# A change to a kernel

A Trainium2 kernel in raw Bass. Each change is traced through the code before it is run; then its result is given, and at the end why.

## The inputs

From the reference program:

~~~python
D_MODEL = 1024
BATCH = 1
SEQ = 512
DEPTH = 1
SSM_EXPAND = 2
SSM_D_INNER = SSM_EXPAND * D_MODEL
SSM_HEAD_DIM = 64
SSM_N_HEADS = SSM_D_INNER // SSM_HEAD_DIM
SSM_N_GROUPS = 4
SSM_D_STATE = 128
SSM_CONV = 4
SSM_CHUNK = 128
SSM_CONV_DIM = SSM_D_INNER + 2 * SSM_N_GROUPS * SSM_D_STATE
ATT_HEAD_DIM = 128
ATT_HEADS_PER_GROUP = 4
ATT_PATTERNS = ((128, 1), (512, 4), (2048, 16))
ATT_N_HEADS = ATT_HEADS_PER_GROUP * len(ATT_PATTERNS)
ATT_QKV_DIM = 3 * ATT_N_HEADS * ATT_HEAD_DIM
ATT_OUT_DIM = ATT_HEADS_PER_GROUP * ATT_HEAD_DIM
ATT_BLOCK = 128
ROPE_THETA = 10000.0
N_BRANCH = 2
D_FF = -(-8 * D_MODEL // (3 * 256)) * 256
IN_PROJ_SIZES = (SSM_D_INNER, SSM_CONV_DIM, SSM_N_HEADS, ATT_QKV_DIM, N_BRANCH * D_MODEL)
IN_PROJ_DIM = sum(IN_PROJ_SIZES)
EPS = 1e-6
DEPTH_2 = 2
N_A_LAYERS = DEPTH_2 // 2
N_B_LAYERS = DEPTH_2 - N_A_LAYERS
A_HEADS = 8
A_HEAD_DIM = D_MODEL // A_HEADS // 2
B_HEADS = 16
B_HEAD_DIM = D_MODEL // B_HEADS
D_FF_2 = 2816
def setup_inputs(seed=0):
    out = dict(first_inputs(seed))
    for name, value in second_inputs(seed + 1).items():
        if name != "x":
            out[name + "_2"] = value
    return out
def setup_inputs(seed=0):
    import zlib
    import numpy as np
    out = dict(_drawn_inputs(seed))
    spreads = {}
    factors = {'b_gate': 8.0,
     'conv_b': 3.439,
     'a_lam_q1_2': 3.432,
     'a_lam_k1_2': 2.911,
     'b_f_2': 21.8,
     'b_norm_pre_2': 4.758}
    for name, (base, spread) in spreads.items():
        noise = np.random.default_rng([zlib.crc32(name.encode()), seed]).standard_normal(out[name].shape)
        drawn = base * np.exp(spread * noise) if base else spread * noise
        out[name] = __import__('jax').numpy.asarray(drawn.astype(out[name].dtype))
    for name, factor in factors.items():
        out[name] = (out[name] * factor).astype(out[name].dtype)
    return out
~~~

## The kernel

This version passes the check below. Parts that the changes do not touch are left out, as marked.

~~~python
import math
from contextlib import ExitStack
import numpy as np
import concourse.bass as bass
from concourse import mybir
F32 = mybir.dt.float32
F32R = mybir.dt.float32r
BF16 = mybir.dt.bfloat16
ACT = mybir.ActivationFunctionType
ALU = mybir.AluOpType
AX = mybir.AxisListType
P = 128
S = 512
NB = S // P
D = 1024
# ... lines 16 to 22 stand in the diff
EPS, SUB_EPS = 1e-6, 1e-5
NEG = -1e30
DI, HD, NG, NS, KCONV = 2048, 64, 4, 128, 4
NH = DI // HD
HG = NH // NG
GW = DI // NG
# ... lines 29 to 33 left out
DFF = 2816
FT = DFF // P
FP = DFF // PANEL
H2 = 8
PAIRS = 4
# ... lines 39 to 50 left out
K512, K1024, K2816 = ((SLAB,) * (k // P // SLAB) for k in (GW, D, DFF))
STREAM = [("C", 2, K1024), ("B", 2, K1024), ("dt", 1, K1024), (("xs", 0), 2, K1024)]
for _g in range(NG):
    STREAM.append((("z", _g), 2, K1024))
    if _g:
        STREAM.append((("so", _g - 1), 4, K512))
    if _g < NG - 1:
        STREAM.append((("xs", _g + 1), 2, K1024))
def QKV1(j):
    if j == 0:
        return [("v1", 0, gi) for gi in range(AG)] + [(n, 0, gi) for gi in range(AG) for n in ("q1", "k1")]
# ... lines 62 to 71 stand in the diff
for _k, _n, _c in STREAM:
    PAN[_k], SLB[_k], SPLIT[_k], NPAN[_k] = _p, _s, _c, _n
    _p += _n
    _s += _n * len(_c)
SLABS = _s
TWINS = {(a, 0): b for a, b in (("C", ("C", 1)), ("ffn1", ("ffn1", 1)), (("q2", 0), (("k2", 0), 0)), ("awo", ("awo", 1)),
                                (("fin", 0), (("fin", 0), 1)), (("k3", 0), ("f", 0)), ("bwo", ("bwo", 1)), (("fin", 1), (("fin", 1), 1)))}
SECOND = {b: a for a, b in TWINS.items()}
def slab_no(key, panel, k):
    if (key, panel) in TWINS:
        return SLB[key] + 2 * k
    if (key, panel) in SECOND:
        return SLB[SECOND[key, panel][0]] + 2 * k + 1
    return SLB[key] + panel * len(SPLIT[key]) + k
def slab_end(key, panel):
    return slab_no(key, panel, len(SPLIT[key]) - 1) + 1
# ... lines 88 to 93 left out
for _g in range(NG):
# ... lines 95 to 97 left out
    if _g == 0:
        SCAN += [("mm", _z, 0, 0, 1), ("xt", 0), ("mm", _z, 0, 1, 2), ("xt", 1), ("sil", ("xs", 0), 1), half(_z, 0, 1), ("xt", 2), ("G", 0)] + _gates[0] + [("D", 0)]
        SCAN += [half(_z, 1, 0), ("xt", 3), ("A", 0), ("D", 1)] + _gates[1] + [half(_z, 1, 1)] + _gates[2] + [("A", 1)] + _gates[3]
        SCAN += [half(_xs, 0, 0), ("D", 2), ("Bp", 0), half(_xs, 0, 1), ("A", 2), ("N", 0), ("D", 3), ("Bp", 1)]
# ... lines 102 to 105 left out
    SCAN += _gates[0] + [half(_z, 1, 0), ("xt", _u + 2), ("Cp", _u - 1)] + _gates[1] + [("A", _u), ("D", _u), half(_z, 1, 1), ("xt", _u + 3)]
    SCAN += _gates[2] + _gates[3] + [("mm", _so, 0), ("A", _u + 1), ("D", _u + 1), ("epi", _so, 0), ("mm", _so, 1), ("Bp", _u), ("epi", _so, 1)]
    SCAN += [("mm", _so, 2), ("N", _u), ("A", _u + 2), ("D", _u + 2), ("epi", _so, 2), ("mm", _so, 3), ("Bp", _u + 1), ("epi", _so, 3)]
# ... lines 109 to 139 left out
for _j in range(2):
    slots = 0
    for _u in range(8 * _j, 8 * _j + 8):
        if _u:
            ATT1.append(("X", _u - 1))
        ATT1.append(("S", _u))
        ATT1 += _epis
        _epis = []
        for _part in ("T", "V", None):
            for t in _fill[_j][len(_fill[_j]) * slots // 24:len(_fill[_j]) * (slots + 1) // 24]:
                ATT1.append(t)
                if t[3] == len(K1024) - 1:
                    _epis.append(("epi", t[1], t[2]))
            slots += 1
            if _part:
                ATT1.append((_part, _u))
# ... lines 156 to 158 left out
ATT1.insert(len(ATT1) - 1, ("X", 15))
# ... lines 160 to 171 left out
for _u in range(16):
    _n = -(-nblk(_u % 4) // 4)
    TB.append(TB[-1] + _n)
    TA.append(TA[-1] + (_n + 1) // 2)
    TV.append(TV[-1] + _n // 2)
def wide(n):
    return 2 * (n // NB) + max(n % NB - 2, 0)
def order2(names):
    project = "awo" if names[0] == "q2" else "bwo"
# ... lines 181 to 194 stand in the diff
            if u < 30:
                out.append(("S", u + 2))
            out += [("W", u - 1)] * (u > 0 and names[0] != "q3")
            if u % NB == 2 and u > NB and names[0] == "q2":
                out.append(("Z", (u - 5) // NB))
            if u > 24:
                out.append(("L", u - 25))
            if u < 31:
                out.append(("D", u + 1))
            out += late
            late = []
            done = (u - 5) // NB
            if u % NB == 1 and u > NB and names[0] == "q2":
                out.append(("Y", done))
# ... lines 209 to 218 stand in the diff
            if u in range(24, 31):
                out.append(("O", u - 24))
    return out + [("W", 31)] + [("Y", 7), ("Z", 7)] * (names[0] == "q2") + [("X", 7), ("O", 7), ("L", 7)]
WEIGHTS = ["w_in", "w_ssm_out", "w_att_out", "w_mix_out", "w_ffn_gate", "w_ffn_up", "w_ffn_down", "a_w_qkv_2", "a_w_o_2", "w_kvf_2",
           "b_w_q_2", "b_w_o_2", "ffn_w_in_2_0", "ffn_w_in_2_1", "ffn_w_out_2_0", "ffn_w_out_2_1"]
def build(nc, I, out):
    ctx = ExitStack()
    with ctx:
        def sem(n):
# ... lines 228 to 241 left out
        raw = [r.put(f"raw{i}", [P, SLAB, PANEL]) for i in range(RAW)]
        whi = [r.put(f"whi{i}", [P, SLAB, PANEL], F32R) for i in range(SPL)]
        wlo = [r.put(f"wlo{i}", [P, SLAB, PANEL], F32R) for i in range(SPL)]
# ... lines 245 to 254 left out
        rstd_bc = r.put("rstd_bc", [P, S])
# ... lines 256 to 344 left out
        q2 = [r.put(f"q2_{j}", [P, 2, S]) for j in range(2)]
        k2 = [r.put(f"k2_{j}", [P, 2, S]) for j in range(2)]
        v2 = [r.put(f"v2_{j}", [P, NB, PANEL]) for j in range(2)]
# ... lines 348 to 364 left out
        w_loaded = [sem(f"w_loaded{n}") for n in range(RAW)]
        slab_go, w_high, slab_split = sem("slab_go"), sem("w_high"), sem("slab_split")
        slab_done = sem("slab_done")
        first_half_done = sem("first_half_done")
        evicted = sem("evicted")
# ... lines 370 to 408 left out
        W = {n: I[n].rearrange("(c p) n -> p c n", p=P) for n in WEIGHTS}
        xT = I["xT"]
        N_FIRST, N_CONST = 3, 9
        def wait(eng, s, v):
            if not isinstance(v, int) or v > 0:
                eng.wait_ge(s, v)
        def source(key, panel, i):
# ... lines 416 to 421 stand in the diff
                return W["w_in"], 0, first + flat, PANEL
            if name == "dt":
                return W["w_in"], 0, DI + XBC, NH
            if name in ("q1", "k1", "v1"):
                part = ("q1", "k1", "v1").index(name)
                return W["w_in"], 0, QKV0 + part * AH * AG * ADIM + (key[2] * AH + 2 * a) * ADIM, PANEL
            if name == "gates":
                return W["w_in"], 0, GATE0 + twin[0] * D + twin[1], PANEL
            if name == "so":
                return W["w_ssm_out"], 4 * a, flat, PANEL
            if name == "ffn1":
                return W[("w_ffn_gate", "w_ffn_up")[twin[0]]], 0, twin[1], PANEL
# ... lines 434 to 448 stand in the diff
            b = 2 * ((PAN[key] + panel) % 2)
            return PS[:, b:b + 2, :].rearrange("p b (t n) -> p (b t) n", n=PANEL)
        def place(key, panel, k, i):
            return slab_no(key, panel, k) if isinstance(i, int) else SLB[key] + panel * len(SPLIT[key]) + k
        TOKEN_MAJOR = ("z", "v1", "v2", "v3")
        block = ctx.enter_context(nc.Block())
        @block.sync
        def _(sp):
            def load_x(n):
                sp.dma_start(XT[:, 2 * n:2 * n + 2, :], xT.rearrange("(c p) t -> p c t", p=P)[:, 2 * n:2 * n + 2, :]).then_inc(x_in[n], 16)
            def fetch_slab(key, panel, k, i):
                w, c0, col, n = source(key, panel, i)
                c0, chunks = c0 + sum(SPLIT[key][:k]), SPLIT[key][k]
# ... lines 462 to 468 stand in the diff
            for k in range(len(K1024)):
                load_x(k)
                fetch_slab("C", 0, k, 0)
                fetch_slab("C", 1, k, 0)
            for key, n, _ in STREAM:
# ... lines 474 to 476 left out
                if (key, 0) in TWINS:
                    twin = TWINS[key, 0]
                    for k in range(len(SPLIT[key]) if key != "C" else 0):
# ... lines 480 to 485 left out
                else:
                    with sp.Fori(first // 2, n // 2) as i:
                        fetch(key, 0, i)
                        fetch(key, 1, i)
            for c in range(DC):
                sp.wait_ge(res_ready, 4 * DC + c + 1)
                sp.dma_start(out[c * P:(c + 1) * P, :], XT[:, c, :]).then_inc(stored, 16)
            sp.wait_ge(stored, 16 * DC)
        @block.gpsimd
        def _(pool):
            def split(s, i):
                slot, raw_slot = s % SPL, s % RAW
                wait(pool, w_loaded[raw_slot], 16 * (s // RAW + i + 1))
                wait(pool, slab_done, s + RAW * i - SPL + 1)
                pool.sem_inc(slab_go, 1)
                nc.gpsimd.tensor_scalar(whi[slot][:], raw[raw_slot][:], 1.0, 1.0, ALU.mult, ALU.mult).then_inc(w_high, 1)
                wait(pool, w_high, s + RAW * i + 1)
                nc.gpsimd.tensor_tensor(wlo[slot][:], raw[raw_slot][:], whi[slot][:].bitcast(F32), ALU.subtract).then_inc(slab_split, 1)
            for s in range(RAW):
                split(s, 0)
            with pool.Fori(0, SLABS // RAW - 1) as i:
                for s in range(RAW):
                    split(RAW + s, i)
            for s in range(SLABS // RAW * RAW, SLABS):
                split(s, 0)
        @block.tensor
        def _(pe):
            def operand(key):
                name = key if isinstance(key, str) else key[0]
                return {"so": (yT_hi, yT_lo), "ao": (o1_hi, o1_lo), "mix": (mix_hi, mix_lo), "down1": (hid_hi, hid_lo),
                        "fout": (hid_hi, hid_lo), "q3": (opB_hi, opB_lo)}.get(name, (opA_hi, opA_lo))
            FIRST_USE = {"C": (op_ready, 0), "ffn1": (op_ready, 8), ("q2", 0): (op_ready, 16), "awo": (op_ready, 24),
                         ("fin", 0): (op_ready, 32), ("k3", 0): (op_ready, 40), ("q3", 0): (op_ready, 48), "bwo": (op_ready, 56),
                         ("fin", 1): (op_ready, 64), "mix": (mix_ready, 0), "down1": (hid_ready, 0),
                         ("fout", 0): (hid_ready, FT), ("fout", 1): (hid_ready, 2 * FT)}
            def chunk(key, panel, s, c, k, total, gate=None):
                hi, lo = operand(key)
                wh, wl = whi[s % SPL], wlo[s % SPL]
                name = key if isinstance(key, str) else key[0]
                if name in TOKEN_MAJOR:
                    for t in range(NB):
                        xh, xl = hi[:, k, t * P:(t + 1) * P], lo[:, k, t * P:(t + 1) * P]
                        for n, (a, b) in enumerate(((xh, wh), (xl, wh), (xh, wl))):
# ... lines 529 to 531 left out
                if gate is not None:
                    pe.wait_ge(op_hi, gate)
                    for m in range(2):
                        ah, al = wh[:, c, m * P:(m + 1) * P], wl[:, c, m * P:(m + 1) * P]
                        nc.tensor.matmul(psum_fm(key, panel, m), ah, hi[:, k, :], start=k == 0, stop=False)
                        nc.tensor.matmul(psum_fm(key, panel, m), al, hi[:, k, :], start=False, stop=False)
                    pe.wait_ge(op_ready, gate)
# ... lines 539 to 545 stand in the diff
                return last
            def twin_mm(key, norm):
                a, b = (key, 0), TWINS[key, 0]
                wait(pe, evicted, 2 * (PAN[a[0]] + 1) - 2)
                wait(pe, evicted, 2 * PAN[key])
                total = sum(SPLIT[key])
                base = FIRST_USE[key][1]
                order = [(t, c) for c in range(total - 2) for t in (a, b)] + [(a, total - 2), (a, total - 1), (b, total - 2), (b, total - 1)]
                for t, c in order:
                    s = slab_no(*t, c // SLAB)
                    if c % SLAB == 0:
                        pe.wait_ge(slab_split, s + 1)
                    last = chunk(*t, s, c % SLAB, c, total, base + c + 1 if t == a else None)
                    if c % SLAB == SLAB - 1:
                        last.then_inc(slab_done, 1)
# ... lines 561 to 564 left out
            def slab(key, panel, k, i=0):
                name = key if isinstance(key, str) else key[0]
                hi, lo = operand(key)
                p = PAN[key] + panel
                nk = len(SPLIT[key])
                s = place(key, panel, k, i)
                if k == 0:
                    wait(pe, evicted, 2 * (p + 2 * i) - 2)
# ... lines 573 to 577 left out
                wh, wl = whi[s % SPL], wlo[s % SPL]
                c0 = sum(SPLIT[key][:k])
                total = sum(SPLIT[key])
                for c in range(SPLIT[key][k]):
                    gate = None
                    if panel == 0 and key in FIRST_USE:
# ... lines 584 to 586 left out
                        else:
                            pe.wait_ge(ready, base + c0 + c + 1)
                    last = chunk(key, panel, s, c, c0 + c, total, gate)
                last.then_inc(slab_done, 1)
# ... lines 591 to 594 left out
            def last_panel(key):
# ... lines 596 to 600 left out
                if first == 0:
                    wait(pe, evicted, 2 * (PAN[key] + panel) - 2)
                for m in range(2):
                    for k in range(first, nk):
# ... lines 605 to 613 left out
                        if m == 1:
                            last.then_inc(slab_done, 1)
                    if m == 0:
                        last.then_inc(first_half_done, 1)
            def sum_squares(k):
                if k == 0:
                    pe.wait_ge(first_in, 16 * N_FIRST)
                if k in NEXT:
                    pe.wait_ge(next_sum, NEXT.index(k) + 1)
# ... lines 623 to 633 left out
            def keep_warm(n, bank=0):
                for _ in range(n):
                    nc.tensor.matmul(AUX[:, bank, :], ident_bf[:], mask1[:, 0:S], start=True, stop=True)
# ... lines 637 to 677 left out
            def narrow_transposes(key, rows, width):
                pe.wait_ge(evicted, 2 * (PAN[key] + 1))
# ... lines 680 to 756 left out
            for tok in ATT1:
# ... lines 758 to 764 left out
                j, hh = h // 2, h % 2
                W1, W0 = w1(qb)
                q0 = qb * P
                if kind == "S":
# ... lines 769 to 773 left out
                    for bank, gi, k0, width, m0 in ((0, 1, 0, W1, S - W1), (1, 2, 0, W1, 2 * S - W1), (2, 0, q0 + P - W0, W0, 2 * S + 2 * P - W0)):
                        nc.tensor.matmul(AUX[:, bank, 0:width], q1[j][:, 2 * gi + hh, q0:q0 + P], k1[j][:, 2 * gi + hh, k0:k0 + width],
                                         start=True, stop=False)
                        last = nc.tensor.matmul(AUX[:, bank, 0:width], ident_bf[:], mask1[:, m0:m0 + width], start=False, stop=True)
# ... lines 778 to 786 left out
                elif kind == "V":
                    pe.wait_ge(pT1_act, TA[u + 1])
                    wait(pe, pT1_dve, TV[u + 1])
                    if qb == 0 and hh == 0:
                        pe.wait_ge(evicted, 2 * (PAN[("v1", j, AG - 1)] + 1))
                    blocks = [(1, b) for b in range(qb + 1)] + [(2, b) for b in range(qb + 1)] + [(0, b) for b in range(max(qb - 1, 0), qb + 1)]
                    for n, (gi, b) in enumerate(blocks):
                        last = nc.tensor.matmul(AUX[:, 2, 0:P], probT[:, n, :], v1[j][:, b, gi * PANEL + hh * P:gi * PANEL + (hh + 1) * P],
                                                start=n == 0, stop=n == len(blocks) - 1)
                    last.then_inc(pv1_done, 1)
                elif kind == "X":
# ... lines 798 to 806 left out
                panel_mm("down1", n)
            last_panel("down1")
            branch_norm(2)
            def attention(names, fox):
                u_base = 32 * fox
                def scores(u):
# ... lines 813 to 820 stand in the diff
                    for e in range(2):
                        rows = slice(64 * e, 64 * e + 64)
                        last = nc.tensor.matmul(AUX[:, e, 0:width], q2[j % 2][rows, hh, q0:q0 + P], k2[j % 2][rows, hh, 0:width],
                                                start=True, stop=True)
                    for e in range(2 * fox):
                        last = nc.tensor.matmul(AUX[:, e, q0:width], ident_bf[:], mask1[:, 2 * S + P:2 * S + 2 * P],
# ... lines 827 to 829 left out
                for tok in order2(names):
                    kind, u = tok[0], tok[1]
                    if kind == "slab":
                        slab(tok[1], tok[2], tok[3])
                    elif kind == "S":
                        scores(u)
                    elif kind == "X":
# ... lines 837 to 844 left out
                        tiles += 1
                    elif kind in "TV":
                        tile, qb = u // NB, u % NB
                        j, hh = tile // 2, tile % 2
                        U = u_base + u
                        if kind == "T":
# ... lines 851 to 858 stand in the diff
                                pe.wait_ge(r2_step, 3 * u + 3)
                            for e in range(1 + fox):
                                if e and qb > 1:
                                    wait(pe, o2_read, 2 * u + 32)
                                bank, b0 = (2 + e, 0) if qb > 1 else (2, e * (qb + 1))
                                for b in range(qb + 1):
# ... lines 865 to 867 left out
                        elif kind == "V":
                            pe.wait_ge(pT2_act, U + 1)
                            if qb == 0 and hh == 0:
                                pe.wait_ge(evicted, 2 * (PAN[(names[2], j)] + 1))
                            if fox:
                                wait(pe, pT2_dve, wide(u + 1))
                                wait(pe, o2_read, 2 * u + 32)
                                for e in range(2):
                                    for b in range(qb + 1):
                                        for q in (slice(0, 64), slice(64, P)):
                                            last = nc.tensor.matmul(AUX[q, 3, e * 64:e * 64 + 64], pT[:, e, b, q],
                                                                    v2[j % 2][:, b, hh * P + e * 64:hh * P + e * 64 + 64], start=b == 0, stop=b == qb)
                            else:
                                wait(pe, o2_read, u)
                                for b in range(qb + 1):
                                    last = nc.tensor.matmul(AUX[:, 3, 0:P], pT[:, u % 2, b, :], v2[j % 2][:, b, hh * P:(hh + 1) * P],
                                                            start=b == 0, stop=b == qb)
                            last.then_inc(pv2_done, 1)
            twin_mm(("q2", 0), 3)
            factors_between(3, ("v2", 0), 0)
            attention(("q2", "k2", "v2"), 0)
            for n in range(2):
                slab("awo", n, 3)
# ... lines 891 to 920 left out
        def _(act):
# ... lines 922 to 941 left out
            def norm(k):
                act.wait_ge(ss_done, k + 1)
                A(std[:], AUX[:, 3, 0:NB], ACT.Sqrt, bias=EPS, scale=1.0 / D).then_inc(std_ready, 1)
            act.wait_ge(warm_ready, 1)
            A(std[:], rstd_bc[:, 0:NB], ACT.Copy).then_inc(table_ready, 1)
# ... lines 947 to 963 left out
            def conv_first(key, panel, q0):
                for m in range(2):
                    q = q0 + m
                    act.wait_ge(evicted, 2 * (PAN[key] + panel) + m + 1)
# ... lines 968 to 1008 left out
            def silu_gate(g, panel):
                key = ("z", g)
                act.wait_ge(slab_done, slab_end(key, panel))
# ... lines 1012 to 1016 left out
            def scan_step(tok):
# ... lines 1018 to 1053 left out
                elif kind == "Cp":
                    g, c = u // NB, u % NB
                    act.wait_ge(aux0_done, USE0[tok] + 1)
                    if g:
                        act.wait_ge(slab_done, slab_end(("so", g - 1), 3))
# ... lines 1059 to 1091 left out
            for tok in ATT1:
                kind, u = tok[0], tok[1]
                if kind == "epi" and tok[1] == "gates":
                    panel = tok[2]
                    for m in range(2):
                        gi, c = panel % 2, 2 * (panel // 2) + m
                        act.wait_ge(evicted, 2 * (PAN["gates"] + panel) + m + 1)
# ... lines 1099 to 1128 left out
            for c in range(DC):
                act.wait_ge(evicted, 2 * PAN["mix"] + c + 1)
# ... lines 1131 to 1133 left out
            def ffn1_body(i):
                for m in range(2):
                    act.wait_ge(evicted, 2 * PAN["ffn1"] + 4 * i + m + 1)
# ... lines 1137 to 1143 left out
            for c in range(DC):
                act.wait_ge(evicted, 2 * PAN["down1"] + c + 1)
# ... lines 1146 to 1152 left out
            def branch_squares(key, k):
                for c in range(DC - 1):
                    act.wait_ge(evicted, 2 * PAN[key] + c + 1)
                    squares(branch[:, c, :], k, c)
                act.wait_ge(slab_done, slab_end(key, 3))
                squares(PS[:, 2 * ((PAN[key] + 3) % 2) + 1, :], k, DC - 1)
                norm(k)
            def fin(l, k):
                def body(i, first):
                    n0 = 44 * l
                    for half in range(2):
                        for m in range(2):
                            j = 2 * half + m
                            act.wait_ge(evicted, 2 * PAN[("fin", l)] + 4 * i + j + 1)
# ... lines 1167 to 1174 left out
                act.wait_ge(first_scaled, UNSCALED.index(k) + 1)
                with act.Fori(0, FP) as i:
                    body(i, False)
            def softmax_units(names, fox):
                for tok in order2(names):
                    kind, u = tok[0], tok[1]
                    if kind in ("slab", "epi"):
# ... lines 1182 to 1184 left out
                    width = (qb + 1) * P
                    if kind == "M":
# ... lines 1187 to 1191 left out
                        for e in range(2):
                            A(sc[:, u % 2, e, 0:width], sc[:, u % 2, e, 0:width], ACT.Exp, bias=bstat[:, u % 4, 2 + e:3 + e],
                              accum_out=bstat[:, u % 4, 4 + e:5 + e]).then_inc(exp2, 1)
                    elif kind == "T":
                        act.wait_ge(tr2_done, 32 + 2 * u + (1 if qb > 1 else 2) if fox else u + 1)
                        if fox and qb < 2:
                            wait(act, pv2_done, U)
                            A(pT[:, 0:2, 0:qb + 1, :], AUX[:, 2, 0:2 * width].rearrange("p (e b q) -> p e b q", e=2, q=P), ACT.Copy).then_inc(pT2_act, 1)
# ... lines 1200 to 1206 left out
                        A(dst, AUX[:, 2, 0:width].rearrange("p (b q) -> p b q", q=P), ACT.Copy).then_inc(pT2_act, 1)
                    elif kind == "W" and not fox:
                        act.wait_ge(o2_read, u + 1)
                        wait(act, o2_stat, u)
                        A(osq[:], osb2[:, tile % 2, qb, :], ACT.Square, accum_out=ostat[:, tile % 2, qb:qb + 1]).then_inc(o2_stat, 1)
                    elif kind == "Y":
                        act.wait_ge(o2_stat, NB * (u + 1))
                        A(ostat[:, u % 2, NB:2 * NB], ostat[:, u % 2, 0:NB], ACT.Sqrt, bias=SUB_EPS, scale=1.0 / P).then_inc(o2_std, 1)
                    elif kind == "X":
# ... lines 1216 to 1222 stand in the diff
                load(negc[:, tile % 2], bass.AP(tensor=c_dram.tensor, offset=2 * tile * S, ap=[[0, P], [S, 2], [1, S]]), negc_in[tile % 2])
            act.wait_ge(lam_step, 3)
            for n in range(2):
                A(lams[:, 2 + n:3 + n], lams[:, n:n + 1], ACT.Exp).then_inc(lam_act, 1)
            prepare(3, opA_hi, "a_norm_pre_2", 0, 0)
            act.wait_ge(evicted, 2 * PAN["down1"] + DC)
# ... lines 1229 to 1232 left out
            softmax_units(("q2", "k2", "v2"), 0)
# ... lines 1234 to 1249 left out
            softmax_units(("q3", "k3", "v3"), 1)
# ... lines 1251 to 1256 left out
        def _(dve):
# ... lines 1258 to 1260 left out
            V.memset(rstd_bc[:], 1.0).then_inc(warm_ready, 1)
# ... lines 1262 to 1278 left out
            def sum_next_squares(k):
                i = NEXT.index(k)
                dve.wait_ge(next_sq, DC * (i + 1))
                V.tensor_reduce(acc[:], next_squares[:], AX.X, ALU.add).then_inc(next_sum, 1)
# ... lines 1283 to 1288 left out
            def copy_first(key, tiles):
                done(key, 0)
                for m in range(2):
                    V.tensor_copy(tiles[m], psum_fm(key, 0, m)).then_inc(evicted, 1)
            def scale_first(key, tiles, gain=None):
                dve.wait_ge(evicted, 2 * PAN[key] + 2)
# ... lines 1295 to 1300 left out
            def broadcast(k):
                dve.wait_ge(bc_done, k + 1)
                V.tensor_copy(rstd_bc[:], AUX[:, 3, :]).then_inc(bc_ready, 1)
                dve.wait_ge(bc_ready, SPREADS.index(k) + 1)
# ... lines 1305 to 1315 left out
            def done(key, panel, i=0):
                dve.wait_ge(slab_done, place(key, panel, len(SPLIT[key]) - 1, i) + 1 + 2 * len(SPLIT[key]) * i)
            def conv_panel(key, panel, q0):
                done(key, panel)
                for m in range(2):
                    wait(dve, conv_t0, q0 + m - 1)
                    wait(dve, conv_tap, 3 * q0 + m - 1 if q0 else 0)
                    V.tensor_tensor(cu[:, m, KCONV - 1:KCONV - 1 + S], psum_fm(key, panel, m), rstd_bc[:], ALU.mult).then_inc(evicted, 1)
# ... lines 1324 to 1338 left out
            V.tensor_reduce(lams[:, 0:2], lamt[:], AX.X, ALU.add).then_inc(lam_step, 1)
# ... lines 1340 to 1363 left out
            def narrow_rows(key, rows, width):
                done(key, 0)
                V.tensor_tensor(rows[:], psum_fm(key, 0, 0)[0:width, :], rstd_bc[0:width, :], ALU.mult).then_inc(evicted, 2)
            def narrow_columns(x, bias, n, width):
                dve.wait_ge(narrow_done, n)
                V.tensor_tensor(x[:], AUX[:, 3, 0:NB * width].rearrange("p (t h) -> p t h", h=width),
                                bias.unsqueeze(1).broadcast_to([P, NB, width]), ALU.add).then_inc(sp_step, 1)
# ... lines 1371 to 1392 left out
            def scan_step(tok):
# ... lines 1394 to 1456 left out
                elif kind == "Cp":
                    dve.wait_ge(y_hi, u + 1)
                    part = slice(c * P, (c + 1) * P)
                    V.tensor_tensor(yT_lo[:, :, part], AUX[:, 0, :].rearrange("p (j t) -> p j t", t=P), yT_hi[:, :, part].bitcast(F32),
                                    ALU.subtract).then_inc(aux0_read, 1)
            def add_scan_out(key, panel):
                done(key, panel)
                for m in range(2):
                    c = 2 * panel + m
                    if key[1] == 0:
                        V.tensor_copy(y_ssm[:, c, :], psum_fm(key, panel, m)).then_inc(evicted, 1)
                    else:
                        V.tensor_tensor(y_ssm[:, c, :], y_ssm[:, c, :], psum_fm(key, panel, m), ALU.add).then_inc(evicted, 1)
            n_rope = [0]
            def rotate_panel(key):
# ... lines 1472 to 1475 left out
                for m in range(2):
                    ps = psum_fm(key, 0, m)
# ... lines 1478 to 1480 left out
                    V.tensor_tensor(rsin[64:P, m, :], ps[0:64], sinr[0:64, :], ALU.mult).then_inc(evicted, 1)
                for m in range(2):
                    dve.wait_ge(evicted, T + m + 1)
                    V.tensor_tensor(dst[:, 2 * gi + m, :], dst[:, 2 * gi + m, :], rsin[:, m, :], ALU.add).then_inc(rope_done, 1)
                n_rope[0] += 2
            def values_panel(key, dst, first):
                done(key, 0)
                for t in range(NB):
                    ins = V.tensor_scalar(dst[:, t, first:first + PANEL], psum_tm(key, 0)[:, t, :], rstd_col[:, t:t + 1], None, ALU.mult)
                    if t % 2:
                        ins.then_inc(evicted, 1)
# ... lines 1492 to 1496 left out
            def scale_rotations():
                dve.wait_ge(rope_in, 32)
                V.tensor_tensor(cosr[:], cosr[:], rstd_bc[:], ALU.mult).then_inc(rope_scaled, 1)
                V.tensor_tensor(sinr[:], sinr[:], rstd_bc[:], ALU.mult).then_inc(rope_scaled, 1)
                dve.wait_ge(rope_scaled, 2)
            for tok in SCAN:
# ... lines 1503 to 1514 left out
                elif tok[0] == "ev":
                    dve.wait_ge(z_ready, 8 * tok[1][1] + 4 * tok[2] + 4)
                    dve.sem_inc(evicted, 2)
                elif tok[0] in ("G", "A", "Bp", "N", "Cp"):
                    scan_step(tok)
            for tok in ATT1:
                kind, u = tok[0], tok[1]
                if kind == "epi" and tok[1] == "gates":
# ... lines 1523 to 1525 left out
                    for m in range(2):
                        wait(dve, gate_sig, 2 * panel + m - 1)
                        V.tensor_tensor(gtmp[:, m, :], psum_fm("gates", panel, m), rstd_bc[:], ALU.mult).then_inc(evicted, 1)
# ... lines 1529 to 1540 left out
                if kind == "S":
                    dve.wait_ge(s1_done, u + 1)
                    V.tensor_reduce(st[:, 0:1], AUX[:, 0:2, 0:W1], AX.XY, ALU.max).then_inc(max1, 1)
                    V.tensor_reduce(st[:, 1:2], AUX[:, 2, 0:W0], AX.X, ALU.max).then_inc(max1, 1)
# ... lines 1545 to 1560 left out
                elif kind == "X":
                    dve.wait_ge(o1_high, u + 1)
                    part = slice(qb * P, (qb + 1) * P)
                    V.tensor_tensor(o1_lo[:, h, part], AUX[:, 3, 0:P], o1_hi[:, h, part].bitcast(F32), ALU.subtract).then_inc(o1_ready, 1)
            dve.wait_ge(gate_sig, 16)
            dve.wait_ge(gate_mul, 8)
            for panel in range(4):
                done("ao", panel)
                for m in range(2):
                    c = 2 * panel + m
                    wait(dve, mix_sum, c - 1)
                    V.tensor_tensor(gtmp[:, m, :], psum_fm("ao", panel, m), gate1[:, c, :], ALU.mult).then_inc(evicted, 1)
                for m in range(2):
                    c = 2 * panel + m
                    dve.wait_ge(evicted, 2 * (PAN["ao"] + panel) + m + 1)
# ... lines 1576 to 1581 left out
            def half_done(key):
                dve.wait_ge(first_half_done, 1 + ("mix", "down1", "awo", ("fout", 0), "bwo", ("fout", 1)).index(key))
            def mix_residual(c):
                dve.wait_ge(x_in[c // 2], 32)
                V.tensor_tensor(XT[:, c, :], XT[:, c, :], psum_fm("mix", c // 2, c % 2), ALU.add).then_inc(evicted, 1)
            def mix_operand(c):
                dve.wait_ge(evicted, 2 * PAN["mix"] + c + 1)
# ... lines 1589 to 1604 left out
            def ffn1(i):
# ... lines 1606 to 1609 left out
                for half in range(first, 2):
                    done("ffn1", half, i)
                    for m in range(2):
                        V.tensor_tensor(facc[:, 2 * half + m, :], psum_fm("ffn1", half, m), rstd_bc[:], ALU.mult).then_inc(evicted, 1)
                if first:
                    scale_first("ffn1", [facc[:, m, :] for m in range(2)])
                for m in range(2):
                    dve.wait_ge(fgate, 2 * i + m + 1)
                    dve.wait_ge(evicted, T + 4 * i + 3 + m)
# ... lines 1619 to 1626 left out
            def down_residual(c):
                V.tensor_tensor(XT[:, c, :], XT[:, c, :], psum_fm("down1", c // 2, c % 2), ALU.add).then_inc(evicted, 1)
# ... lines 1629 to 1642 left out
            def chunks(scale, add, k, ready0, nxt, first):
# ... lines 1644 to 1658 left out
            def residual(key, k, name, first, nxt, layer, first_panel):
                def evict(c):
                    V.tensor_copy(branch[:, c, :], psum_fm(key, c // 2, c % 2)).then_inc(evicted, 1)
# ... lines 1662 to 1680 left out
            def fin(l, k):
                key = ("fin", l)
                def evict(i, half, ahead=0):
# ... lines 1684 to 1687 left out
                    for m in range(2):
                        V.tensor_tensor(fu[:, 2 * half + m, 2:2 + S], psum_fm(key, half, m), rstd_bc[:], ALU.mult).then_inc(evicted, 1)
# ... lines 1690 to 1723 left out
                    evict(i, 0, 1)
                    taps(i, 1)
                    products(i)
                    evict(i, 1, 1)
                taps(FP - 1, 0)
# ... lines 1729 to 1744 stand in the diff
                    if kind == "slab":
                        continue
                    if kind == "epi":
                        qkv2(tok[1])
                        continue
                    U = 32 * fox + u
                    tile, qb = u // NB, u % NB
                    width = (qb + 1) * P
                    st = bstat[:, u % 4]
                    if kind == "M":
# ... lines 1755 to 1757 left out
                        x = sc[:, u % 2, :, 0:width]
                        if fox:
                            dve.wait_ge(negc_in[tile % 2], 16 * (tile // 2 + 1))
                            bias = [negc[:, tile % 2, e, 0:width] for e in range(2)]
                        else:
                            bias = [tbias[:, tile, S - width:S]] * 2
                            if u == 0:
                                dve.wait_ge(tbias_in, 16)
                        for e in range(2):
                            ins = V.tensor_tensor_reduce(x[:, e], AUX[:, e, 0:width], bias[e], 1.0, 4.0 * NEG, ALU.add, ALU.max, st[:, e:e + 1])
# ... lines 1768 to 1770 left out
                    elif kind == "T" and fox and qb > 1:
                        dve.wait_ge(tr2_done, 32 + 2 * u + 2)
                        wait(dve, pv2_done, U)
                        V.tensor_copy(pT[:, 1, 0:qb + 1, :], AUX[:, 3, 0:width].rearrange("p (b q) -> p b q", q=P)).then_inc(pT2_dve, 1)
                    elif kind == "D":
# ... lines 1776 to 1863 left out
def kernel(**inputs):
# ... lines 1865 to 1880 left out
    for n, v in data.items():
        arrays[f"in_{n}_dram"] = v = np.ascontiguousarray(v)
        I[n] = nc.dram_tensor(f"in_{n}_dram", v.shape, mybir.dt.from_np(v.dtype), kind="ExternalInput").ap()
# ... lines 1884 to 1887 left out
~~~

## The check

Each version is built for the chip and then run in the instruction-level simulator with its race detector on. The run must end, and the outputs must be finite and agree with the reference within bounds. A version can fail by a data race, a semaphore race, a deadlock, NaN or inf, wrong values, a read of memory that it has not written, or a refusal by the build. The simulator fills memory that was never written with NaN and refuses most reads of bytes that still belong to an earlier tile.

## Change 1, to the kernel above

~~~diff
--- before.py
+++ after.py
@@ -16,7 +16,7 @@
 DC = D // P
 PANEL = 256
 SLAB = 2
-WARM_FACTORS, WARM_RESIDUAL, WARM_UNIT = 2, 12, 7
+WARM_FACTORS, WARM_RESIDUAL = 2, 12
 WARM_START = 6
 RAW = 8
 SPL = 4
@@ -62,10 +62,17 @@
     return [(n, j, gi) for gi in range(AG) for n in ("q1", "k1", "v1")]
 STREAM += [(k, 1, K1024) for k in QKV1(0)] + [(("so", 3), 4, K512)] + [(k, 1, K1024) for k in QKV1(1)]
 STREAM += [("gates", 8, K1024), ("ao", 4, K512), ("mix", 4, K1024), ("ffn1", 2 * FP, K1024), ("down1", 4, K2816)]
-STREAM += [((n, j), 1, K1024) for j in range(PAIRS) for n in ("q2", "k2", "v2")]
+K_HEAD = (2 * SLAB,) * (D // P // (2 * SLAB))
+def last_pair(names):
+    j = PAIRS - 1
+    q, k, v = names
+    return [((q, j, 0), 1, K_HEAD), ((k, j, 0), 1, K_HEAD), ((v, j), 1, K1024), ((q, j, 1), 1, K_HEAD), ((k, j, 1), 1, K_HEAD)]
+def ready_key(name, j, hh):
+    return (name, j, hh) if j == PAIRS - 1 else (name, j)
+STREAM += [((n, j), 1, K1024) for j in range(PAIRS - 1) for n in ("q2", "k2", "v2")] + last_pair(("q2", "k2", "v2"))
 STREAM += [("awo", 4, K1024), (("fin", 0), 2 * FP, K1024), (("fout", 0), 4, K2816)]
 STREAM += [(k, 1, K1024) for k in (("k3", 0), "f", ("v3", 0), ("q3", 0))]
-STREAM += [((n, j), 1, K1024) for j in range(1, PAIRS) for n in ("q3", "k3", "v3")]
+STREAM += [((n, j), 1, K1024) for j in range(1, PAIRS - 1) for n in ("q3", "k3", "v3")] + last_pair(("q3", "k3", "v3"))
 STREAM += [("bwo", 4, K1024), (("fin", 1), 2 * FP, K1024), (("fout", 1), 4, K2816)]
 PAN, SLB, SPLIT, NPAN = {}, {}, {}, {}
 _p = _s = 0
@@ -181,14 +188,21 @@
     out = [("S", 0), ("M", 0), ("D", 0)]
     late = []
     for j in range(PAIRS):
-        fill = [("slab", (n, j + 1), 0, h) for n in names for h in range(4)] if j < PAIRS - 1 else []
+        if j < PAIRS - 2:
+            fill = [("slab", (n, j + 1), 0, h) for n in names for h in range(4)]
+        else:
+            fill = [("slab", k, 0, h) for k, _, c in last_pair(names)[:3] for h in range(len(c))]
         if j == 0:
             lead, fill = fill[:2], fill[2:]
         for n in range(9 - 2 * (j == 0), len(fill) + 3, 2):
             fill.insert(n, None)
         if j == PAIRS - 1:
-            fill = [None] * 2 + [("slab", project, n, k) for k in range(3) for n in range(2)]
+            fill = [("slab", k, 0, h) for k, _, c in last_pair(names)[3:] for h in range(len(c))]
+            fill += [t for k in range(3) for n in range(2) for t in (None, ("slab", project, n, k))]
         for u in range(8 * j, 8 * j + 8):
+            if j == PAIRS - 1:
+                out += late
+                late = []
             if u < 31:
                 out.append(("M", u + 1))
             out += (lead + [("S", 1)]) * (u == 0) + [("W", u - 1)] * (u > 0 and names[0] == "q3") + [("T", u)]
@@ -209,10 +223,10 @@
             for part in ("V", "X"):
                 if part == "X" and u % NB == 2 and u > NB and names[0] == "q2":
                     out.append(("X", done))
-                if fill and (j < PAIRS - 1 or part == "X"):
+                if fill:
                     t = fill.pop(0)
                     out += [t] * (t is not None)
-                    if t is not None and t[1] != project and t[3] == len(K1024) - 1:
+                    if t is not None and t[1] != project and t[3] == len(SPLIT[t[1]]) - 1:
                         late = [("epi", t[1], t[2])]
                 if part == "V":
                     out += [("X", done)] * (u % NB == 2 and u > NB and names[0] == "q3") + [("V", u)]
@@ -416,6 +430,8 @@
             name = key if isinstance(key, str) else key[0]
             a = None if isinstance(key, str) else key[1]
             flat = (panel + 2 * i) * PANEL
+            head = key[2] * P if len(key) == 3 and a == PAIRS - 1 else 0
+            width = P if len(key) == 3 and a == PAIRS - 1 else PANEL
             twin = panel % 2, (panel // 2 + i) * PANEL
             if name in ("C", "B", "xs", "z"):
                 first = {"C": DI + DI + NG * NS, "B": DI + DI, "xs": DI + GW * (a or 0), "z": GW * (a or 0)}[name]
@@ -434,15 +450,17 @@
             if name == "fin":
                 return W[f"ffn_w_in_2_{a}"], 0, twin[0] * DFF + twin[1], PANEL
             if name in ("q2", "k2", "v2"):
-                return W["a_w_qkv_2"], 0, ("q2", "k2", "v2").index(name) * D + a * PANEL, PANEL
+                return W["a_w_qkv_2"], 0, ("q2", "k2", "v2").index(name) * D + a * PANEL + head, width
             if name in ("k3", "v3"):
-                return W["w_kvf_2"], 0, ("k3", "v3").index(name) * D + a * PANEL, PANEL
+                return W["w_kvf_2"], 0, ("k3", "v3").index(name) * D + a * PANEL + head, width
             if name == "q3":
-                return W["b_w_q_2"], 0, a * PANEL, PANEL
+                return W["b_w_q_2"], 0, a * PANEL + head, width
             if name == "f":
                 return W["w_kvf_2"], 0, 2 * D, BH
             return W[{"ao": "w_att_out", "mix": "w_mix_out", "down1": "w_ffn_down", "awo": "a_w_o_2", "bwo": "b_w_o_2",
                       "fout": f"ffn_w_out_2_{a}"}[name]], 0, flat, PANEL
+        def by_head(slab):
+            return slab[:].rearrange("p c n -> p (c n)").rearrange("p (c n) -> p c n", n=P)
         def psum_fm(key, panel, m):
             return PS[:, 2 * ((PAN[key] + panel) % 2) + m, :]
         def psum_tm(key, panel):
@@ -462,7 +480,8 @@
                 s = place(key, panel, k, i)
                 wait(sp, slab_split, s + 2 * len(SPLIT[key]) * i - RAW + 1)
                 cols = slice(col, col + n) if isinstance(col, int) else bass.ds(col, n)
-                sp.dma_start(raw[s % RAW][:, 0:chunks, 0:n], w[:, c0:c0 + chunks, cols]).then_inc(w_loaded[s % RAW], 16)
+                slot = by_head(raw[s % RAW]) if n == P else raw[s % RAW][:, 0:chunks, 0:n]
+                sp.dma_start(slot, w[:, c0:c0 + chunks, cols]).then_inc(w_loaded[s % RAW], 16)
             def fetch(key, panel, i=0):
                 for k in range(len(SPLIT[key])):
                     fetch_slab(key, panel, k, i)
@@ -539,7 +558,10 @@
                     for m in range(2):
                         last = nc.tensor.matmul(psum_fm(key, panel, m), wh[:, c, m * P:(m + 1) * P], lo[:, k, :], start=False, stop=k == total - 1)
                     return last
-                for m in range(1 if name in ("dt", "f") else 2):
+                one_head = SPLIT[key] == K_HEAD
+                if one_head:
+                    wh, wl = by_head(wh), by_head(wl)
+                for m in range(1 if name in ("dt", "f") or one_head else 2):
                     ah, al = wh[:, c, m * P:(m + 1) * P], wl[:, c, m * P:(m + 1) * P]
                     for n, (a, b) in enumerate(((ah, hi), (ah, lo), (al, hi))):
                         last = nc.tensor.matmul(psum_fm(key, panel, m), a, b[:, k, :], start=k + n == 0, stop=k == total - 1 and n == 2)
@@ -813,8 +835,8 @@
                     tile, qb = u // NB, u % NB
                     j, hh = tile // 2, tile % 2
                     width, q0 = (qb + 1) * P, qb * P
-                    if qb == 0 and hh == 0:
-                        pe.wait_ge(evicted, 2 * (max(PAN[(names[0], j)], PAN[(names[1], j)]) + 1))
+                    if qb == 0 and (hh == 0 or j == PAIRS - 1):
+                        pe.wait_ge(evicted, 2 * (max(PAN[ready_key(n, j, hh)] for n in names[:2]) + 1))
                     if u == 0:
                         pe.wait_ge(first_scaled, UNSCALED.index(7 if fox else 3) + 1)
                     wait(pe, sc_ready, u_base + u)
@@ -851,8 +873,6 @@
                             wait(pe, oT_ready, tiles)
                             if fox and u == 0:
                                 pe.wait_ge(c_ready, 1)
-                            if u in (24, 25):
-                                keep_warm(WARM_UNIT, 2)
                             if fox:
                                 wait(pe, exp2, 2 * U + 2)
                             else:
@@ -1216,7 +1236,7 @@
                         act.wait_ge(ot2_done, 8 * fox + u + 1)
                         A(oT[:, u, :], AUX[:, 2, :], ACT.Copy, scale=1.0 if fox else subg[:, 0:1]).then_inc(oT_ready, 1)
                     elif kind == "O":
-                        act.wait_ge(slab_done, slab_end((names[2], PAIRS - 1), 0))
+                        act.wait_ge(slab_done, slab_end((names[1], PAIRS - 1, 1), 0))
                         act.wait_ge(oT_ready, 8 * fox + u + 1)
                         A(opA_hi[:, u, :], oT[:, u, :], ACT.Copy).then_inc(op_hi, 1)
             def load_negc(tile):
@@ -1729,16 +1749,17 @@
                 taps(FP - 1, 1)
                 products(FP - 1)
             def qkv2(key):
-                name, j = key
+                name, j = key[:2]
                 if name[0] == "v":
                     values_panel(key, v2[j % 2], 0)
                     return
                 done(key, 0)
-                for m in range(2):
+                for m in key[2:] or range(2):
+                    ps = psum_fm(key, 0, m if len(key) == 2 else 0)
                     if name[0] == "q":
-                        V.scalar_tensor_tensor(q2[j % 2][:, m, :], psum_fm(key, 0, m), 0.125, rstd_bc[:], ALU.mult, ALU.mult).then_inc(evicted, 1)
+                        V.scalar_tensor_tensor(q2[j % 2][:, m, :], ps, 0.125, rstd_bc[:], ALU.mult, ALU.mult).then_inc(evicted, len(key) - 1)
                     else:
-                        V.tensor_tensor(k2[j % 2][:, m, :], psum_fm(key, 0, m), rstd_bc[:], ALU.mult).then_inc(evicted, 1)
+                        V.tensor_tensor(k2[j % 2][:, m, :], ps, rstd_bc[:], ALU.mult).then_inc(evicted, len(key) - 1)
             def softmax_units(names, fox):
                 for tok in order2(names):
                     kind, u = tok[0], tok[1]
~~~

### Trace

1. The hunks in order.
 - (a) Constant `WARM_UNIT` dropped.
 - (b) `K_HEAD`, `last_pair` and `ready_key` added. STREAM's last pair of each attention layer becomes five entries, which changes `PAN`, `SLB` and `SPLIT`.
 - (c) `order2`: the fill for pairs 2 and 3, and where `late` is emitted for pair 3.
 - (d) `order2`: fill is popped in both parts, and the epilogue test uses `SPLIT`.
 - (e) `source`: head offset and width.
 - (f) q/k columns of width 128, and `by_head` added.
 - (g) DMA destination in `raw`.
 - (h) `chunk`: by-head view of `whi`/`wlo`, one `m`.
 - (i) `scores`: wait on `evicted` also for head 1 of pair 3.
 - (j) `keep_warm` at units 24 and 25 removed.
 - (k) ACT token "O": the `slab_done` threshold before writing `opA_hi`.
 - (l) `qkv2`: one head per key, `evicted` +2.

2. Numbering. `K_HEAD` = (4,)*2 = (4,4). The last pair takes 2+2+4+2+2 = 12 slabs, as three keys of 4 did, so `SLABS` is unchanged. It takes 5 panels instead of 3, so later panels move by 2 per layer and the bank parity `PAN % 2` of the looped keys is kept. `K512` is (2,2) and `K1024` is (2,2,2,2), so `SPLIT[key] == K_HEAD` matches only the new keys.

3. Slab contents. A raw slot is [128, 2, 256] = 512 elements per partition, and `by_head` views it as [128, 4, 128]. The DMA source is `w[:, c0:c0+4, 128 columns]`, with c0 = 0 then 4, so shapes agree and the whole slot is written. Could another key return n == 128? "dt" gives NH = 32, "f" gives BH, the rest PANEL. Could the strings "mix", "awo", "bwo" (length 3) trip `len(key) == 3`? Their `a` is None, so no. ("q1", j, gi) has j of 0 or 1, not 3. The load is closed by those values.

4. Matmul. In `slab`, c runs 0..3 and k = c0+c runs 0..7. `start=k + n == 0` holds once, and stop falls at k = 7, n = 2. Only bank m = 0 of the panel is written. `qkv2` reads `psum_fm(key, 0, 0)` for a three-part key and writes row m = key[2], since `key[2:]` is (0,) or (1,), both non-empty. `evicted` rises by len(key)-1 = 2 there, and by 1 twice for a two-part key. Both give 2 per panel.

5. Fill for pair 2 (units 16..23). There are 8 slabs and one None appended at the end. Unit 16 holds q head 0 slabs 0 and 1, unit 17 holds k head 0, units 18 and 19 hold v. Epilogues fall in units 17, 18 and 20. They write `q2[1]`, `k2[1]` and `v2[1]`, last used by pair 1 (units 8..15). S(15) was issued in unit 13 and V(15) in unit 15. `M` on the DVE for unit 17 follows scores issued after S(15), and TensorE matmuls complete in program order by the Trainium skill's TensorE page, so q and k are safe. For v, the lines that would order V(15) before unit 20's epilogue are partly left out; by then several units have been read back.

6. Readiness. S(24) is issued in unit 22 and waits for `evicted` through ("k2",3,0), evicted in unit 18. S(28) is issued in unit 26 and waits for ("k2",3,1). Its epilogue is emitted at the start of unit 26, before `M(27)`. V(24) waits for ("v2",3), evicted in unit 20. No cycle arises from these waits on their own.

7. Fill for pair 3. `last_pair(names)[3:]` is the two head-1 keys, 4 slabs, then 12 entries alternating None and a project slab: 16 entries for 16 slots. Per unit the code pops before V(u) in part "V" and again in part "X":
 - unit 24: (q,3,1) slab 0, V(24), (q,3,1) slab 1, then token O(0);
 - unit 25: T(25), ..., (k,3,1) slab 0, V(25), (k,3,1) slab 1, then O(1);
 - unit 26: None, V(26), awo panel 0 slab 0.
 The awo slabs stay in the X part of units 26..31. Panel waits: (k,3,1) needs v evicted (unit 20), and awo panel 1 in unit 27 needs (k,3,1) evicted (start of unit 26). These hold.

8. The operand. Head-1 projections read `opA_hi`, which O(u) overwrites, so the ACT wait is raised: `act.wait_ge(slab_done, slab_end((names[1], PAIRS - 1, 1), 0))`. `slab_end` is the number of slab 1 of ("k2",3,1), plus 1. Data safety of `opA_hi` holds. Can the wait be met where it stands? O(0) is placed by `if u in range(24, 31): out.append(("O", u - 24))`, at the end of unit 24. This line is unchanged.

9. ACT walks the same `order2(names)` list. Its O(0) precedes its T(25). The increment needed is the one on (k,3,1) slab 1, which PE issues in unit 25 after V(25). PE's V(25) begins with `pe.wait_ge(pT2_act, U + 1)` = 26 in layer A. ACT makes one `pT2_act` increment per T token, in `A(dst, AUX[:, 2, 0:width]...).then_inc(pT2_act, 1)`. T(0)..T(24) give 25, and the 26th is T(25)'s, behind O(0) in ACT's stream.

10. Could something else release either side? `slab_done` is raised only by PE, once per slab in order. When PE stands at V(25) it has completed (k,3,1) slab 0, so `slab_done` is one short of the threshold. Lines 1200 to 1206 of ACT's T branch are left out, but the printed fox path with qb < 2 also makes one increment per unit and PE's threshold is U + 1 for both layers, so one per unit is what the counts require. The wait sits in ACT's own stream, and the Trainium skill's overview gives each engine one instruction stream with its own program counter, so T(25) cannot pass it. The cycle is ACT O(0) → PE slab (k,3,1) 1 → PE V(25) → ACT T(25) → ACT O(0).

11. In the earlier version, O waited for ("v2",3). Its slabs were all filled during pair 2 (units 16..23), ahead of O(0), so the cycle is new. It does not depend on timing.

12. Remaining places. `keep_warm` wrote AUX bank 2 with scratch matmuls that carried no increment, so removing them drops no signal. The `WARM_UNIT` name has no printed use left. `by_head` takes `slab` as a parameter and so does not clash with the PE function. Layer B has the same token order and the same O wait, but is not reached.

13. Weighing. Loading, matmul, eviction counts and panel parity all close. The O(0) wait closes a loop between ACT and PE at units 24 and 25 of the first second-layer attention, certain on every schedule and before any output is stored. No earlier race or refusal was found. The forecast is a hang with ACT waiting on `slab_done` and PE waiting on `pT2_act`.

Verdict before the run: it deadlocks (chance of passing: 4 in 100).

### Result

The version deadlocked.

~~~text
DeadlockException: Deadlock detected!
simulate(): machine quiescent with 8 timeline(s) still parked — deadlock:
  Core 0: PE waits for ACT, ACT waits for PE.
  The program has branches, so an instruction said to be still to come may never run.
  Core 0: PE is stuck at I-8833 (EventSemaphore, just before kernel.py:903): pT2_act (Sem215) is 25 and must be >= 26. ACT I-14559 (Activation, kernel.py:1227) would add 1, but comes 5 instructions after I-14552, where ACT is stuck; 38 more instructions would add to it.
  Core 0: ACT is stuck at I-14552 (EventSemaphore, just before kernel.py:1241): slab_done (Sem119) is 423 and must be >= 424. PE I-8848 (Matmult, kernel.py:567) would add 1, but comes 14 instructions after I-8833, where PE is stuck; 220 more instructions would add to it.
  Core 0: PL is stuck at I-1563 (EventSemaphore, just before kernel.py:520): slab_done (Sem119) is 423 and must be >= 424. PE I-8848 (Matmult, kernel.py:567) would add 1, but comes 14 instructions after I-8833, where PE is stuck; 220 more instructions would add to it.
  Core 0: DVE is stuck at I-17493 (TensorTensor, kernel.py:1288): op_hi (Sem122) is 24 and must be >= 25. ACT I-14553 (Activation, kernel.py:1241) would add 1, but comes 1 instruction after I-14552, where ACT is stuck; 47 more instructions would add to it.
  Core 0: SP is stuck at I-956 (DMACopy, kernel.py:484): slab_split (Sem118) is 427 and must be >= 428. PL I-1538 (TensorTensor, kernel.py:522) adds 1 on each pass of its loop, and PL is stuc
~~~

## Trying a fix

Steps 9 and 10 found it: ACT is stuck in `O(0)` with `slab_done` 423 of 424, PE before V(25) with `pT2_act` 25 of 26. DVE, with `op_hi` 24 of 25, and Pool follow. `O(0)` must come after unit 25's last slab, and `L(0)` after `O(0)`.

~~~diff
--- before.py
+++ after.py
@@ -212,6 +212,6 @@
             if u % NB == 2 and u > NB and names[0] == "q2":
                 out.append(("Z", (u - 5) // NB))
-            if u > 24:
-                out.append(("L", u - 25))
+            if u > 25:
+                out += [("L", 0)] * (u == 26) + [("L", u - 25)]
             if u < 31:
                 out.append(("D", u + 1))
@@ -231,6 +231,6 @@
                 if part == "V":
                     out += [("X", done)] * (u % NB == 2 and u > NB and names[0] == "q3") + [("V", u)]
-            if u in range(24, 31):
-                out.append(("O", u - 24))
+            if u in range(25, 31):
+                out += [("O", 0)] * (u == 25) + [("O", u - 24)]
     return out + [("W", 31)] + [("Y", 7), ("Z", 7)] * (names[0] == "q2") + [("X", 7), ("O", 7), ("L", 7)]
 WEIGHTS = ["w_in", "w_ssm_out", "w_att_out", "w_mix_out", "w_ffn_gate", "w_ffn_up", "w_ffn_down", "a_w_qkv_2", "a_w_o_2", "w_kvf_2",
~~~

`O(0)` and `O(1)` now follow T(25) and the last head-1 slab; `L(0)` and `L(1)` follow in unit 26, ahead of the first project slab, which needs both chunks. Token counts and their order within each kind are unchanged, and both attention layers take their "O" and "L" tokens from these lines. The raised `slab_done` wait stays. What remains is a fault that the hang hid, in left-out lines or the by-head slabs, so a pass is likely. Chance of passing: 86 in 100.

The patched version passed the check.

The run confirms that the deadlock is gone and that the counts close in both attention layers; no chip run was made. The patch cures the fault: both head-1 keys and the raised `slab_done` guard stay, and the tokens are ordered to suit. It gives up nothing that change 1 could use: `O(0)` and `L(0)` each come one unit later, but the raised wait already held chunk 0 back until unit 25's last slab. Layer B, step 12's other place, takes its "O" and "L" tokens from the same lines.

## Why change 1 failed

The rule comes from the code and the message: a wait must not precede, in its own engine's stream, an instruction that the awaited increment depends on. Before the change the "O" wait named a slab that stood ahead of it in the shared token list, which protected these lines.

The kernel would hang on a chip too: the Trainium skill's overview page gives each engine its own stream and semaphore waits, and its hang page names unsatisfiable waits as a cause.

The trace in hindsight. The forecast of a hang was right; steps 9 and 10 decided it, and they hold. Step 8 is too wide in "Head-1 projections read `opA_hi`": in layer B `operand` gives "q3" `opB_hi`, while the "k3" slab that the wait names does read `opA_hi`.

Step 12 is false in "Layer B has the same token order": `order2` places W and X differently for "q3" and emits Y and Z only for "q2". The relevant order O(0), T(25), slab 0, V(25), slab 1 is shared.

Step 5 is false where it says that the lines ordering V(15) before the v epilogue are partly left out. `values_panel` begins with `done(key, 0)`, which waits for the last slab of the v key. TensorE issues that slab in unit 19, after V(15) in unit 15, and its matmuls complete in program order, as step 5 itself uses for q and k.

To carry over. When a change raises a wait, or moves the wait or the work that it covers, check that no instruction on which the awaited increment depends, directly or through other engines, stands behind that wait in the waiting engine's own stream.
